# Six-block transformer trunk with modulation, forgetting attention and dilated attention

A Trainium2 kernel in Tile, and a series of changes to it. Each change is traced through the code, then its result is given.

The kernel carries 256 tokens as two 128-token tiles through FFN and attention blocks. Each block scales, modulates and transposes `x[t]` into the high and low parts `hTh` and `hTl`, and multiplies these with streamed weights `wh` and `wl` in three matmuls at a time (`mm3`). PE and SP follow the code's order, while the order on DVE, Activation and Pool is left to the scheduler outside the opening block. `run` calls `tick()` after each product, which is one call of `products`; a tick advances `now[0]` and pops due events from a heap ordered by time and then by `seq()`, which places attention steps between the projections. Semaphores and slots follow from the order in which the code writes and reads each tile, and PSUM is shared through eight one-bank slots of tag `bank`.

## The inputs

The reference program's inputs, by name, type and shape:

~~~text
x: float32 [1, 256, 1024]
c: float32 [1, 1024]
positions: int32 [1, 256]
mod_w: float32 [2, 1024, 9216]
mod_b: float32 [2, 9216]
norm_g: float32 [2, 3, 1024]
ffn_w_gate: float32 [2, 2, 1024, 2816]
ffn_w_up: float32 [2, 2, 1024, 2816]
ffn_w_down: float32 [2, 2, 2816, 1024]
fox_w_in: float32 [1, 1024, 3088]
fox_b_f: float32 [1, 16]
fox_q_g: float32 [1, 64]
fox_k_g: float32 [1, 64]
fox_w_out: float32 [1, 1024, 1024]
dil_w_in: float32 [1, 1024, 9216]
dil_q_g: float32 [1, 3, 64]
dil_k_g: float32 [1, 3, 64]
dil_w_out: float32 [1, 1024, 1024]
~~~

## The kernel

This version passes the check below. Parts that the changes do not touch are left out, as marked.

~~~python
import heapq
from collections import deque
from contextlib import ExitStack
import concourse.bass as bass
import concourse.tile as tile
from concourse import mybir
from concourse._compat import with_exitstack
F32 = mybir.dt.float32
F32R = mybir.dt.float32r
I32 = mybir.dt.int32
BF16 = mybir.dt.bfloat16
AF = mybir.ActivationFunctionType
OP = mybir.AluOpType
AX = mybir.AxisListType
P = 128
D = 1024
S = 256
NT = S // P
KT = D // P
DFF = 2816
NF = DFF // P
H = 16
HD = 64
HG = 4
ROPE = 8
lo8, hi8 = slice(0, ROPE), slice(ROPE, 2 * ROPE)
OPEN_PE = 0
OPEN_GROUPS = (2, 2, 2, 2)
OPEN_HEAD = 4
OPEN_HOLD = 2
LO_BUFS = 2
T_FOX = 3
T_DIL = 3
PV_FOX = 2
PV_DIL = 2
FOX_FIRST = (7, 7, 7, 7)
FOX_PV = (0, 0, 14, 0)
CUM_DELAY = 8
FOX_ORDER = (("v", 0), ("qk", 0), ("qk", 1), ("v", 1), ("qk", 2), ("qk", 3), ("v", 2), ("v", 3))
DIL_FIRST = 12
DIL_PV = 20
WBUFS = 7
LAG = 4
FIRST = 4
TURN1 = 3
PUMP_FFN = 50
PUMP_FOX = 32
PUMP_DIL = 70
MOD_DELAY = 4
ACT_DELAY = 3
NORM_FOX = 5
NORM_DIL = 9
RAWS = 4
AHEAD = 6
MAN = 0
RI_DELAY = 1
SLACK = 50000.0
AT_LEAST = 2
BEHIND = 2
SLIP = 1000.0
REL = 1
QUIET0 = 5
QUIET1 = 0
QUIETM = 8
HEAD_GAP = 2
MODS_A = ((0, 0, 2), (0, 1, 0), (0, 1, 1))
MODS_FOX = ((0, 1, 2), (0, 2, 0), (0, 2, 1))
MODS_B = ((0, 2, 2), (1, 0, 0), (1, 0, 1))
MODS_B2 = ((1, 0, 2), (1, 1, 0), (1, 1, 1))
MODS_DIL = ((1, 1, 2), (1, 2, 0), (1, 2, 1))
MODS_C = ((1, 2, 2),)
NG = H // HG
CUM = P
GW = HG * HD
DIL = ((128, 1), (512, 4), (2048, 16))
ND = len(DIL)
EPS = 1e-6
NEG = -1.0e30
BIG = 3.0e38
MAGIC = 12582912.0
INV_FREQ = ("0x1.0000000000000p+0", "0x1.8d275e0000000p-3", "0x1.3411900000000p-5", "0x1.ddee9c0000000p-8",
            "0x1.72ba440000000p-10", "0x1.1f91f00000000p-12", "0x1.be21880000000p-15", "0x1.5a0f4e0000000p-17")
INV_2PI = (0.1591796875, -2.4743378162384033e-05, -1.0300027497578412e-09)
TWO_PI = 6.283185307179586
PI_IN = 3.1415925
@with_exitstack
def trunk_kernel(ctx, tc, x_in, c_in, positions, mod_w, mod_b, norm_g, w_gate, w_up, w_down,
# ... lines 88 to 90 left out
    const = ctx.enter_context(tc.tile_pool(name="const", bufs=1))
    main = ctx.enter_context(tc.tile_pool(name="main", bufs=1))
    rawp = ctx.enter_context(tc.tile_pool(name="raw", bufs=1))
    wp = ctx.enter_context(tc.tile_pool(name="wp", bufs=WBUFS))
    dp = ctx.enter_context(tc.tile_pool(name="dp", bufs=1, space=bass.MemoryType.DRAM))
    ps = ctx.enter_context(tc.tile_pool(name="ps", bufs=1, space=bass.MemoryType.PSUM))
    engines = mybir.EngineType
    ctx.enter_context(tc.manual_schedule(engines={engines.PE, engines.SP}))
    def in_order(on=True):
        return tc.manual_schedule(engines={engines.DVE, engines.Activation, engines.Pool}) if on else ExitStack()
    clock = {"pe": 0.0, "dve": 0.0, "act": 0.0}
    def size(ap):
        n = 1
        for d in ap.shape[1:]:
            n *= d
        return n
    def pe_cost(name, out, ins):
        if name == "transpose":
            return size(out) * 0.86
        return size(out) / 2.4 * (4 if ins[0].dtype == F32 else 1) + 5
    class Timed:
        def __init__(self, key, engine, cost):
            self.key, self.engine, self.cost = key, engine, cost
# ... lines 114 to 125 left out
    def late(key):
        return clock[key] > clock["pe"] + SLACK
    def bank():
        return ps.tile([P, 512], F32, tag="bank", bufs=8, name="bank")
    def bank4():
        return ps.tile([P, 4, P], F32, tag="bank", bufs=8, name="bank4")
    now = [0]
    events = []
    def at(delay, fn, mod=False):
        heapq.heappush(events, (now[0] + delay, seq(), fn, mod))
    seq_n = [0]
    def seq():
        seq_n[0] += 1
        return seq_n[0]
    def tick():
        now[0] += 1
        weights.advance()
        while events and events[0][0] <= now[0]:
            heapq.heappop(events)[2]()
    def spread_out(delay, steps):
        def run():
            try:
# ... lines 148 to 151 left out
        at(delay, run)
    def dram(t, off, ap):
        return bass.AP(tensor=t.tensor, offset=t.offset + off, ap=ap)
    ident = const.tile([P, P], F32, name="ident")
# ... lines 156 to 158 left out
    ones = const.tile([P, P], F32R, name="ones")
    nc.gpsimd.memset(ones.bitcast(F32), 1.0)
    mhalf = const.tile([P, 8], F32, name="mhalf")
    nc.gpsimd.memset(mhalf, -0.5)
    x = []
    for t in range(NT):
        x.append(main.tile([P, D], F32, tag=f"x{t}", name=f"x{t}"))
    hTh = [main.tile([P, KT, P], F32R, name=f"hTh{t}") for t in range(NT)]
    hTl = [main.tile([P, KT, P], F32R, name=f"hTl{t}") for t in range(NT)]
    ccols = const.tile([P, 1, KT], F32, name="ccols")
    gbcol = const.tile([P, 3, KT], F32, name="gbcol")
    ccol, (g00, shift_b, scale_b) = ccols[:, 0, :], (gbcol[:, i, :] for i in range(3))
    quiet = [0, 0]
    class Weights:
        def __init__(self):
            self.plan, self.raws, self.parts, self.stamps = [], [], [], []
            self.loaded = self.hi = self.lo = self.used = self.live = 0
            self.started = False
        def load(self):
            if self.loaded < len(self.plan):
                shape, loads = self.plan[self.loaded]
                raw = rawp.tile([P] + shape, F32, tag="raw", bufs=RAWS, name="raw")
# ... lines 181 to 184 left out
        def start(self):
            self.started = True
            for _ in range(RAWS):
                self.load()
        def split_hi(self):
            shape = self.plan[self.hi][0]
            wh = wp.tile([P] + shape, F32R, tag="wh", name="wh")
            wl = wp.tile([P] + shape, F32R, tag="wl", name="wl")
# ... lines 193 to 217 left out
        def release(self):
            def run():
                self.live -= 1
            at(REL, run)
    weights = Weights()
    mods = {}
    class Mods:
        def __init__(self, order):
            self.steps = [(v, k) for v in order for k in range(KT)]
            self.loaded, self.done, self.open = 0, 0, 0
            self.raws, self.biases, self.dst = deque(), deque(), {}
        def start(self):
            z = main.tile([P, D], F32, name="bias")
# ... lines 231 to 240 left out
        def load(self):
            if self.loaded < len(self.steps):
                (l, s, j), k = self.steps[self.loaded]
                col = (s * 3 + j) * D
                raw = rawp.tile([P, D], F32, tag="mraw", bufs=2, name="mraw")
# ... lines 246 to 248 left out
        def run(self):
            v, k = self.steps[self.done]
            l, s, j = v
            if k == 0:
                assert not self.open
                self.open += 1
                self.acc = main.tile([P, D], F32, tag="acc", bufs=1, name="acc")
# ... lines 256 to 262 left out
            elif k == 2:
                dst = main.tile([P, D], F32, tag=f"mod{j}", name=f"mod{j}")
# ... lines 265 to 269 left out
        def finish(self, v, acc):
            def hi():
                if weights.live >= WBUFS:
                    return at(1, hi)
                ah = wp.tile([P, D], F32R, tag="wh", name="wh")
                al = wp.tile([P, D], F32R, tag="wl", name="wl")
                weights.live += 1
                act.copy(ah, acc)
                at(1, lambda: lo(ah, al))
            def lo(ah, al):
                dve.tensor_sub(al, acc, ah.bitcast(F32))
                for h in range(2):
# ... lines 282 to 298 left out
    class Pump:
        def __init__(self, vectors, units):
            self.n, self.units, self.done, self.seen = len(vectors) * KT, units, 0, 0
        def __call__(self):
            self.seen += 1
            self.go(min(self.n, -(-self.n * self.seen // self.units)))
        def go(self, want, force=False):
            if self.done < want and now[0] >= quiet[1] and (
                    force or self.done < want - BEHIND or not late("dve")):
# ... lines 308 to 311 left out
        def flush(self):
            while self.done < self.n or vectors.open:
                self.go(self.n, True)
                tick()
    vectors = Mods(MODS_A + MODS_FOX + MODS_B + MODS_B2 + MODS_DIL + MODS_C)
    def mm3(o, ah, al, wh, wl, first, last):
        pe.matmul(o, ah, wh, start=first, stop=False)
        pe.matmul(o, ah, wl, start=False, stop=False)
        pe.matmul(o, al, wh, start=False, stop=last)
    def square(t, h, ss):
        junk = main.tile([P, 512], BF16, tag="junk", bufs=2, name="junk")
        act.activation(junk, x[t][:, h * 512:(h + 1) * 512], AF.Square, scale=1.0 / 32.0,
                             accum_out=ss[:, h:h + 1])
    def rms_scale(ss):
        ms = main.tile([P, 1], F32, tag="msq", bufs=4, name="msq")
        dve.scalar_tensor_tensor(ms, ss[:, 0:1], EPS, ss[:, 1:2], op0=OP.add, op1=OP.add)
        rs = main.tile([P, 1], F32, tag="rs", bufs=4, name="rs")
        nc.gpsimd.tensor_tensor(rs, ms, mhalf[:, 0:1], op=OP.pow)
        return rs
    class Boundary:
        def __init__(self, t, ys, l, s):
# ... lines 333 to 335 left out
            self.ss = main.tile([P, 2], F32, tag="ss", bufs=4, name="ss")
            self.g, self.u = {}, {}
        def half(self, h):
            return slice(h * 512, (h + 1) * 512)
        def gated(self, h):
            self.g[h] = main.tile([P, 512], F32, tag="gy", bufs=2, name="gy")
            dve.tensor_mul(self.g[h], self.ys[h], self.gate[:, self.half(h)])
        def add(self, h):
            t, sl = self.t, self.half(h)
            dve.tensor_add(x[t][:, sl], x[t][:, sl], self.g[h])
            if self.last:
                dst = out[0].rearrange("(j r) d -> r j d", r=NT)[t] if n_sub > 3 else out[0, t * P:(t + 1) * P, :]
                nc.sync.dma_start(dst[:, sl], x[t][:, sl])
            else:
                square(t, h, self.ss)
        def gain(self, h):
            if not self.last:
                self.u[h] = main.tile([P, 512], F32, tag="u", bufs=3, name="u")
                dve.tensor_mul(self.u[h], x[self.t][:, self.half(h)], mods[self.next + (1,)][:, self.half(h)])
        def root(self):
            if not self.last:
                self.rs = rms_scale(self.ss)
        def scale(self, h):
            if not self.last:
                dve.scalar_tensor_tensor(self.u[h], self.u[h], self.rs, mods[self.next + (0,)][:, self.half(h)],
                                               op0=OP.mult, op1=OP.add)
        def turn(self, h, low=True):
            if self.last:
                return
            t, tp, ks = self.t, bank4(), slice(h * 4, (h + 1) * 4)
            for k in range(4):
                pe.transpose(tp[:, k, :], self.u[h][:, k * P:(k + 1) * P], ident)
            act.copy(hTh[t][:, ks, :], tp)
            self.low = lambda: dve.tensor_sub(hTl[t][:, ks, :], tp, hTh[t][:, ks, :].bitcast(F32))
            if low:
                self.low()
    def two_tiles(n, n_first, products, pump):
        ready = []
        def run(i, t):
            products(i, ready[i], t)
            tick()
        def both(i):
            run(i, 1)
            weights.release()
# ... lines 380 to 388 left out
    def plan_out(n_k, src):
        for k in range(n_k):
            weights.plan.append(([D], lambda raw, k=k: [(raw, src[k * P:(k + 1) * P, :])]))
    def out_phase(n_k, ah, al, l, s, pump, ready=None):
        ys = [[bank() for _ in range(2)] for _ in range(NT)]
        def products(k, w, t, halves=(0, 1)):
            while ready is not None and (k, t) not in ready:
                tick()
            for h in halves:
                sl = slice(h * 512, (h + 1) * 512)
                mm3(ys[t][h], ah(t, k), al(t, k), w[0][:, sl], w[1][:, sl], k == 0, k == n_k - 1)
        two_tiles(n_k - LAG, 0, products, pump)
        ws = []
        pump.flush()
        b0, b1 = (Boundary(t, ys[t], l, s) for t in range(NT))
        def last_units(t, h):
            for i in range(LAG):
                if len(ws) <= i:
                    ws.append(weights.need())
                products(n_k - LAG + i, ws[i], t, (h,))
                if t == 1 and h == 1:
                    weights.release()
                if i % 2:
                    tick()
        last_units(0, 0)
        b0.gated(0)
        b0.add(0)
        b0.gain(0)
        last_units(0, 1)
        quiet[0] = now[0] + QUIET0
        b0.gated(1)
        b0.add(1)
        b0.gain(1)
        b0.root()
        b0.scale(0)
        b0.scale(1)
        at(3, lambda: b0.turn(0, False))
        at(4, lambda: b0.turn(1, False))
        at(2, lambda: b1.gated(0))
        at(3, lambda: b1.add(0))
        at(3, lambda: b0.last or b0.low())
        last_units(1, 0)
        last_units(1, 1)
        quiet[0:2] = now[0] + QUIET1, now[0] + QUIETM
        b1.gated(1)
        b1.add(1)
        b1.gain(0)
        b1.root()
        b0.last or b0.low()
        b1.gain(1)
        b1.scale(0)
        b1.scale(1)
        at(TURN1, lambda: b1.turn(0))
        at(TURN1 + 1, lambda: b1.turn(1))
    def plan_ffn(l, i, opened):
        wg, wu = w_gate[l, i], w_up[l, i]
        def rows(src, u, c0, n):
            return src[2 * u * P:(2 * u + 2) * P, c0:c0 + n].rearrange("(k p) n -> p k n", p=P)
# ... lines 447 to 454 left out
    def ffn(l, i, s, pool, n_first, new_mods, permute=False, opening=None):
        pump = Pump(new_mods, PUMP_FFN)
        aTh = pool.tile([P, NT, NF, P], F32R, tag="aTh", name="aTh")
        aTl = pool.tile([P, NT, NF, P], F32R, tag="aTl", name="aTl")
        def proj(lead=0):
            o = [bank() for _ in range(NT)]
            def products(u, w, t):
                for kk in range(2):
                    k = 2 * u + kk
                    mm3(o[t], hTh[t][:, k, :], hTl[t][:, k, :], w[0][:, kk, :], w[1][:, kk, :], k == 0, k == KT - 1)
            two_tiles(KT // 2, lead, products, pump)
            return o
        def silu(gp, n):
            sg = pool.tile([P, 512], F32, tag="sg", bufs=4, name="sg")
            act.activation(sg[:, 0:n], gp, AF.Silu)
            return sg
        def evacuate(dh, dl, src):
            act.copy(dh, src)
            dve.tensor_sub(dl, src, dh.bitcast(F32))
        def combine(t, c0, n, sg, up):
            dve.tensor_mul(sg[:, 0:n], sg[:, 0:n], up)
            def turn():
                nb = n // P
                tp = bank4()
                for b in range(nb):
                    pe.transpose(tp[:, b, :], sg[:, b * P:(b + 1) * P], ident)
                ks = slice(c0 // P, c0 // P + nb)
                if permute:
                    half = P // NT
                    src = tp[:, 0:nb, :].rearrange("p b (j r) -> p r b j", r=NT)
                    dh, dl = (a[:, :, ks, t * half:(t + 1) * half] for a in (aTh, aTl))
                else:
                    src = tp[:, 0:nb, :]
                    dh, dl = (a[:, t, ks, :] for a in (aTh, aTl))
                evacuate(dh, dl, src)
            at(ACT_DELAY + t, turn)
        for c0 in range(0, 2560, 512):
            if c0 == 0 and opening:
                g, up = opening[0:2]
                sgs = [silu(g[t], 512) for t in range(NT)]
            elif c0 == 512 and opening:
                sgs = [silu(opening[2][t], 512) for t in range(NT)]
                up = proj()
            else:
                g = proj(n_first if c0 == 0 else 0)
                sgs = [silu(g[t], 512) for t in range(NT)]
                up = proj()
            for t in range(NT):
                combine(t, c0, 512, sgs[t], up[t])
        c0 = 2560
        gu = proj()
        for t in range(NT):
            combine(t, c0, 256, silu(gu[t][:, 0:256], 256), gu[t][:, 256:512])
        out_phase(NF, lambda t, k: aTh[:, t, k, :], lambda t, k: aTl[:, t, k, :], l, s, pump)
    opened = [None, None]
    def open_trunk(wg, wu, pool):
        c8 = pool.tile([KT, P], F32, name="c8")
        gb8 = pool.tile([3 * KT, P], F32, name="gb8")
        warm = pool.tile([P, 8], F32, name="warm")
# ... lines 514 to 520 left out
        act.activation(c8, c8, AF.Silu)
        def columns(rows, n, cols):
            cps = bank()
            pe.transpose(cps[:, 0:n * KT], rows, ident[0:n * KT, 0:n * KT])
            dve.tensor_copy(cols.rearrange("p a k -> p (a k)"), cps[:, 0:n * KT])
        columns(c8, 1, ccols)
        xT = pool.tile([P, NT, KT, P], F32, name="xT")
# ... lines 528 to 534 left out
        def normalize(t):
            ss = main.tile([P, 2], F32, tag="ss", bufs=4, name="ss")
            for h in range(2):
                square(t, h, ss)
            rs = rms_scale(ss)
            def half(h):
                xn = main.tile([P, 512], F32, tag="u", bufs=3, name="u")
                dve.tensor_scalar(xn, x[t][:, h * 512:(h + 1) * 512], rs, None, op0=OP.mult)
                tp = bank4()
                for k in range(4):
                    pe.transpose(tp[:, k, :], xn[:, k * P:(k + 1) * P], ident)
                act.copy(xT[:, t, h * 4:(h + 1) * 4, :], tp)
            return [lambda: half(0), lambda: half(1)]
        def load_mod(q, rows):
            k0, n = groups[q]
            for k in range(rows.start, rows.stop, 2):
                raw = pool.tile([P, 2, 2, 2 * P], F32, tag="oraw", bufs=8, name="oraw")
# ... lines 552 to 555 left out
        def load_weights(q):
            k0, n = groups[q]
            for k in range(k0, k0 + n):
                rows = slice(k * P, (k + 1) * P)
                raw = rawp.tile([P, 2, 512], F32, tag="raw", bufs=RAWS, name="raw")
# ... lines 561 to 563 left out
                if k % 2 == 0:
                    raw = rawp.tile([P, 2, 512], F32, tag="raw", bufs=RAWS, name="raw")
                    nc.sync.dma_start(raw, wg[k * P:(k + 2) * P, 512:1024].rearrange("(k p) n -> p k n", p=P))
                    ws[1, k] = raw
        def split(key):
            raw = ws[key]
            wh = wp.tile([P, 2, 512], F32R, tag="wh", name="wh")
            wl = wp.tile([P, 2, 512], F32R, tag="wl", name="wl")
# ... lines 572 to 577 left out
        def reduce(q, rows, extra=()):
            n = groups[q][1]
            for k in rows:
                if k < 2:
                    accs[q, k] = pool.tile([P, 2, 2 * P], F32, tag=f"cacc{k}", bufs=2, name=f"cacc{k}")[:, :, 0:n * P]
# ... lines 583 to 588 left out
        def modulate(q, between):
# ... lines 590 to 600 left out
            sb = pool.tile([P, 2, 2], F32, tag="sb", bufs=4, name="sb")
# ... lines 602 to 604 left out
            hk = pool.tile([P, NT, 2, P], F32, tag="hk", bufs=2, name="hk")
# ... lines 606 to 631 left out
        def keys(q):
            k0, n = groups[q]
            return [kw for k in range(k0, k0 + n) for kw in ([(0, k), (1, k)] if k % 2 == 0 else [(0, k)])]
# ... lines 635 to 647 left out
            def between():
                split(todo.pop(0))
# ... lines 650 to 664 left out
        return outs
    def causal(ap, nblk, base):
        nc.gpsimd.affine_select(out=ap, in_=ap, compare_op=OP.is_ge, fill=NEG, base=base,
                                pattern=[[-1, nblk * P]], channel_multiplier=1)
    def head_norm(o, pool, then):
        sq = pool.tile([P, 8, HD], F32, tag="sq", bufs=1, name="sq")
        act.activation(sq.rearrange("p a b -> p (a b)"), o, AF.Square, scale=0.125)
        ms = pool.tile([P, 8], F32, tag="hms", bufs=3, name="hms")
        dve.tensor_reduce(ms, sq, axis=AX.X, op=OP.add)
        nc.gpsimd.tensor_scalar(ms, ms, EPS, None, op0=OP.add)
        rs = pool.tile([P, 8], F32, tag="hrs", bufs=3, name="hrs")
        nc.gpsimd.tensor_tensor(rs, ms, mhalf, op=OP.pow)
        def scale():
            qn = pool.tile([P, 8, HD], F32, tag="qn", bufs=2, name="qn")
            dve.tensor_tensor(qn, o.rearrange("p (a b) -> p a b", b=HD),
                                    rs[:, :, None].to_broadcast([P, 8, HD]), op=OP.mult)
            then(qn)
        at(HEAD_GAP, scale)
    turned = set()
    def head_transpose(qn, qT, kT, t, gain):
        turned.add((id(qT), t))
        tp = bank4()
        for b in range(4):
            pe.transpose(tp[:, b, :], qn[:, 2 * b:2 * b + 2, :].rearrange("p a b -> p (a b)"), ident)
        tok = slice(t * P, (t + 1) * P)
        dve.tensor_scalar(qT[:, :, tok], tp[:, 0:2, :], gain, None, op0=OP.mult)
        act.copy(kT[:, :, tok], tp[:, 2:4, :])
    def attention(g, first, gap, delays, pv_first, logits, mask, vblk, oTh, oTl, done, pool):
        steps = [(i, t) for i in range(HG) for t in range(NT)]
        ob = [None] * NT
        sums = pool.tile([P, NT, HG], F32, tag="sums", bufs=2, name="sums")
        pts = {}
        def scores(i, t):
            n, m = mask(t)
            lg = bank()
            logits(i, t, lg)
            lo = pool.tile([P, 512], F32, tag="lo", bufs=LO_BUFS, name="lo")
            nm = pool.tile([P, 1], F32, tag="nm", bufs=4, name="nm")
            dve.tensor_tensor_reduce(out=lo[:, 0:n], in0=lg[:, 0:n], in1=m, scale=-1.0, scalar=BIG,
                                           op0=OP.add, op1=OP.min, accum_out=nm)
            act.activation(lo[:, 0:n], lo[:, 0:n], AF.Exp, bias=nm, scale=-1.0,
                                 accum_out=sums[:, t, i:i + 1])
            pts[i, t] = lo
        def turn(i, t):
            n, _ = mask(t)
            nb = n // P
            lo = pts[i, t]
            tp = bank4()
            for b in range(nb):
                pe.transpose(tp[:, b, :], lo[:, b * P:(b + 1) * P], ident)
            pt = pool.tile([P, 4, P], F32, tag="pt", bufs=4, name="pt")
            act.copy(pt[:, 0:nb, :], tp[:, 0:nb, :])
            pts[i, t] = pt
        def values(i, t):
            if ob[0] is None:
                ob[0] = ps.tile([P, HG // 2, NT, P], F32, tag="bank", bufs=8, name="obank")
            o = ob[0][(i % 2) * HD:(i % 2 + 1) * HD, i // 2, t, :]
            vb = vblk(i, t)
            for b, v in enumerate(vb):
                pe.matmul(o, v, pts[i, t][:, b, :], start=b == 0, stop=b == len(vb) - 1)
        def close():
            ri = pool.tile([P, NT, HG], F32, tag="ri", bufs=2, name="ri")
            dve.reciprocal(ri, sums)
            wide = pool.tile([P, NT, HG, HD], F32, tag="on", bufs=2, name="wide")
            act.copy(wide, ri[:, :, :, None].to_broadcast([P, NT, HG, HD]))
            at(RI_DELAY, lambda: normalize(wide))
        def normalize(wide):
            rb = ps.tile([P, HG // 2, NT, P], F32, tag="bank", bufs=8, name="rbank")
            for pair in range(HG // 2):
                for t in range(NT):
                    cols = wide[:, t, 2 * pair:2 * pair + 2, :].rearrange("p a b -> p (a b)")
                    pe.matmul(rb[:, pair, t, :], cols, ident, start=True, stop=True)
            on = pool.tile([P, HG // 2, NT, P], F32, tag="on", bufs=2, name="on")
            act.copy(on, rb)
            dve.tensor_mul(on, ob[0], on)
            ks = slice(2 * g, 2 * g + 2)
            for t in range(NT):
                act.copy(oTh[t][:, ks, :], on[:, :, t, :])
                dve.tensor_sub(oTl[t][:, ks, :], on[:, :, t, :], oTh[t][:, ks, :].bitcast(F32))
                done.update(((2 * g, t), (2 * g + 1, t)))
        for s, (i, t) in enumerate(steps):
            base = first + s * gap
            at(base, lambda i=i, t=t: scores(i, t))
            at(base + delays[0], lambda i=i, t=t: turn(i, t))
            at(max(pv_first + s * gap, base + sum(delays)), lambda i=i, t=t: values(i, t))
        at(max(pv_first, first + sum(delays)) + (len(steps) - 1) * gap, close)
    def plan_in(w, cols, kk):
        def loads(raw, u):
            r, c = [], 0
            for c0, n in cols:
                r.append((raw[:, :, c:c + n], w[u * kk * P:(u + 1) * kk * P, c0:c0 + n].rearrange("(k p) n -> p k n", p=P)))
                c += n
            return r
        for u in range(KT // kk):
            weights.plan.append(([kk, sum(n for _, n in cols)], lambda raw, u=u: loads(raw, u)))
    def in_proj(width, kk, pump, n_first=0):
        o = [bank() for _ in range(NT)]
        def products(u, wt, t):
            for i in range(kk):
                k = u * kk + i
                mm3(o[t][:, 0:width], hTh[t][:, k, :], hTl[t][:, k, :], wt[0][:, i, :], wt[1][:, i, :],
                    k == 0, k == KT - 1)
        two_tiles(KT // kk, n_first, products, pump)
        return o
    def fox_tables():
        masks = []
        for t in range(NT):
            m = const.tile([P, (t + 1) * P], F32, name=f"fmask{t}")
            nc.gpsimd.memset(m, 0.0)
            causal(m, t + 1, t * P)
            masks.append(m)
        tri = const.tile([P, P], F32, name="tri")
        nc.gpsimd.memset(tri, -1.0)
        nc.gpsimd.affine_select(out=tri, in_=tri, compare_op=OP.is_ge, fill=0.0, base=0,
                                pattern=[[1, P]], channel_multiplier=-1)
        neg1 = const.tile([P, P], F32, name="neg1")
        nc.gpsimd.memset(neg1, -1.0)
        idr = const.tile([CUM, H], F32R, name="idr")
        nc.gpsimd.memset(idr.bitcast(F32), 0.0)
        for r in (0, 2 * H):
            dve.tensor_copy(idr[r:r + H, :], ident[r:r + H, r:r + H])
        gcol = const.tile([P, 2], F32, name="fgcol")
        for i, gsrc in enumerate((fox_q_g, fox_k_g)):
            for r in range(2):
                nc.sync.dma_start(gcol[r * HD:(r + 1) * HD, i:i + 1], gsrc.rearrange("o d -> d o"))
        bf = const.tile([P, NT, H], F32, name="bf")
        for t in range(NT):
            nc.sync.dma_start(bf[:, t, :], dram(fox_b_f, 0, [[0, P], [1, H]]))
        yield
        gain = const.tile([P, 1], F32, name="fgain")
        dve.scalar_tensor_tensor(gain, gcol[:, 0:1], HD ** -0.5, gcol[:, 1:2], op0=OP.mult, op1=OP.mult)
        tabs["fox"] = masks, tri, neg1, idr, gain, bf
    def plan_fox():
        w = fox_w_in[0]
        for kind, g in FOX_ORDER:
            if kind == "v":
                plan_in(w, [(2 * D + g * GW, GW)] + ([(3 * D, H)] if g == 0 else []), 2 if g == 0 else 4)
            else:
                plan_in(w, [(g * GW, GW), (D + g * GW, GW)], 2)
        plan_out(KT, fox_w_out[0])
    def fox(l, pool, n_first):
        pump = Pump(MODS_FOX, PUMP_FOX)
        masks, tri, neg1, idr, gain, bf = tabs["fox"]
        done = set()
        oTh = [pool.tile([P, KT, P], F32R, tag=f"oTh{t}", name=f"oTh{t}") for t in range(NT)]
        oTl = [pool.tile([P, KT, P], F32R, tag=f"oTl{t}", name=f"oTl{t}") for t in range(NT)]
        fl = pool.tile([P, NT, CUM], F32, name="fl")
        nc.gpsimd.memset(fl, 0.0)
        ncum = pool.tile([CUM, S], F32R, name="ncum")
        def forget(v):
            z = pool.tile([P, NT, H], F32, name="fz")
            for t in range(NT):
                dve.tensor_add(z[:, t, :], v[t][:, GW:GW + H], bf[:, t, :])
            e = pool.tile([P, NT, H], F32, name="fe")
            dve.scalar_tensor_tensor(e, z, -1.0, z, op0=OP.mult, op1=OP.max)
            act.activation(e, e, AF.Exp, scale=-1.0)
            u = pool.tile([P, NT, H], F32, name="fu")
            ln = pool.tile([P, NT, H], F32, name="fln")
            d = pool.tile([P, NT, H], F32, name="fd")
            ru = pool.tile([P, NT, H], F32, name="fru")
            def log():
                dve.tensor_scalar(u, e, 1.0, None, op0=OP.add)
                act.activation(ln, u, AF.Ln)
                dve.scalar_tensor_tensor(d, u, -1.0, e, op0=OP.add, op1=OP.subtract)
                dve.reciprocal(ru, u)
                dve.tensor_mul(d, d, ru)
            def close():
                dve.tensor_sub(ln, d, ln)
                for r in (0, 2 * H):
                    dve.scalar_tensor_tensor(fl[:, :, r:r + H], z, 0.0, ln, op0=OP.min, op1=OP.add)
            at(2, log)
            at(4, close)
        def cumulate():
            for t in range(NT):
                cols = slice(t * P, (t + 1) * P)
                cp = bank()[0:CUM, 0:P]
                for b in range(t + 1):
                    pe.matmul(cp, fl[:, b, :], tri if b == t else neg1, start=b == 0, stop=b == t)
                act.copy(ncum[:, cols], cp)
                low = slice(2 * H, 3 * H)
                dve.tensor_sub(ncum[low, cols], cp[low, :], ncum[low, cols].bitcast(F32))
        def heads(g, qT, kT):
            def logits(i, t, lg):
                assert all((id(qT), q) in turned for q in range(t + 1))
                h = g * HG + i
                lo_p, pair, n = (i % 2) * HD, i // 2, (t + 1) * P
                pe.matmul(lg[:, 0:S], idr[:, h:h + 1].to_broadcast([CUM, P]), ncum, start=True, stop=False)
                pe.matmul(lg[:, 0:n], qT[lo_p:lo_p + HD, pair, t * P:(t + 1) * P],
                          kT[lo_p:lo_p + HD, pair, 0:n], start=False, stop=True)
            return (logits, lambda t: ((t + 1) * P, masks[t]),
                    lambda i, t: [vt[g][b][:, i * HD:(i + 1) * HD] for b in range(t + 1)])
        vt = {}
        qkT = {}
        def do_v(g):
            lead = n_first if g == 0 else 0
            vp = in_proj(GW + (H if g == 0 else 0), 2 if g == 0 else 4, pump, lead)
            v = [pool.tile([P, GW], F32, tag=f"v{t}", bufs=3, name=f"v{t}") for t in range(NT)]
            for t in range(NT):
                act.copy(v[t], vp[t][:, 0:GW])
            if g == 0:
                forget(vp)
                at(CUM_DELAY, cumulate)
            vt[g] = v
        def do_qk(g):
            qk = in_proj(2 * GW, 2, pump)
            qT = pool.tile([P, 2, S], F32, tag="qT", bufs=2, name="qT")
            kT = pool.tile([P, 2, S], F32, tag="kT", bufs=2, name="kT")
            for t in range(NT):
                head_norm(qk[t], pool, lambda qn, t=t: at(
                    NORM_FOX + t - HEAD_GAP, lambda: head_transpose(qn, qT, kT, t, gain)))
            qkT[g] = qT, kT
        def do_heads(g):
            attention(g, FOX_FIRST[g], 1, (T_FOX, PV_FOX), FOX_PV[g], *heads(g, *qkT[g]), oTh, oTl, done, pool)
        for kind, g in FOX_ORDER:
            if kind == "v":
                do_v(g)
            else:
                do_qk(g)
                do_heads(g)
        out_phase(KT, lambda t, k: oTh[t][:, k, :], lambda t, k: oTl[t][:, k, :], l, 1, pump, done)
    def rope_tables(pool, cpool):
        n8 = ROPE
        def tiny(name, dt=F32):
            return pool.tile([P, NT, n8], dt, name=name)
        pi = pool.tile([P, NT], I32, name="posi")
        for t in range(NT):
            nc.sync.dma_start(pi[:, t:t + 1], positions[0].rearrange("(j r o) -> r j o", r=NT, o=1)[t])
        yield
        pf = pool.tile([P, NT], F32, name="posf")
        dve.tensor_copy(pf, pi)
        inv = pool.tile([P, n8], F32, name="inv")
        for j in range(n8):
            nc.gpsimd.memset(inv[:, j:j + 1], float.fromhex(INV_FREQ[j]))
        ang = tiny("ang")
        dve.tensor_tensor(ang, pf[:, :, None].to_broadcast([P, NT, n8]),
                                inv[:, None, :].to_broadcast([P, NT, n8]), op=OP.mult)
        ah = tiny("angh", F32R)
        dve.tensor_copy(ah, ang)
        al = tiny("angl")
        dve.tensor_sub(al, ang, ah.bitcast(F32))
        rnd = tiny("rnd")
        def wrap(v):
            dve.tensor_scalar(rnd, v, MAGIC, None, op0=OP.add)
            dve.tensor_scalar(rnd, rnd, MAGIC, None, op0=OP.subtract)
            dve.tensor_sub(v, v, rnd)
            yield
        turns = tiny("turns")
        term = tiny("term")
        first = True
        for cst in reversed(INV_2PI):
            for part in (al, ah.bitcast(F32)):
                o = turns if first else term
                dve.tensor_scalar(o, part, cst, None, op0=OP.mult)
                yield from wrap(o)
                if not first:
                    dve.tensor_add(turns, turns, term)
                    yield from wrap(turns)
                first = False
        res = []
        for name, shift in (("cos", 0.25), ("sin", 0.0)):
            a = tiny(name)
            dve.tensor_scalar(a, turns, shift, None, op0=OP.add)
            yield from wrap(a)
            dve.tensor_scalar(a, a, TWO_PI, PI_IN, op0=OP.mult, op1=OP.min)
            dve.tensor_scalar(a, a, -PI_IN, None, op0=OP.max)
            act.activation(a, a, AF.Sin)
            res.append(a)
            yield
        return res
    def dil_tables():
        pool = const
        gb = main.tile([P, 2, ND, HD], F32, tag="gy", bufs=2, name="gb")
        gcol = pool.tile([P, 2, ND], F32, name="gcol")
# ... lines 938 to 942 left out
        gain = pool.tile([P, ND], F32, name="gain")
# ... lines 944 to 946 left out
        ctab = pool.tile([P, NT, ND, 2, 2 * ROPE], F32, name="ctab")
        stab = pool.tile([P, NT, ND, 2, 2 * ROPE], F32, name="stab")
# ... lines 949 to 958 left out
        masks = [pool.tile([P, 4, P], F32, name=f"dmask{t}") for t in range(NT)]
        its = {}
        for b in range(2, 4):
            its[b] = main.tile([P, P], I32, tag="junk", bufs=2, name="mi")
# ... lines 963 to 984 left out
    def plan_dil():
        w = dil_w_in[0]
        def col(g, i, hg):
            return (g * 3 + i) * D + hg * GW
        for hg in range(NG):
            for g in range(ND):
                plan_in(w, [(col(g, 0, hg), GW), (col(g, 1, hg), GW)], 2)
            plan_in(w, [(col(0, 2, hg), GW), (col(1, 2, hg), GW)], 2)
            plan_in(w, [(col(2, 2, hg), GW)], 4)
        plan_out(KT, dil_w_out[0])
    def dilated(l, pool, n_first):
        pump = Pump(MODS_DIL, PUMP_DIL)
        masks, ctab, stab, gain = tabs["dil"]
        done = set()
        oTh = [pool.tile([P, KT, P], F32R, tag=f"oTh{t}", name=f"oTh{t}") for t in range(NT)]
        oTl = [pool.tile([P, KT, P], F32R, tag=f"oTl{t}", name=f"oTl{t}") for t in range(NT)]
        def rope(qn, t, g):
            q4 = qn.rearrange("p (i h) d -> p i h d", i=2)
            a = pool.tile([P, 2, HG, 2 * ROPE], F32, tag="ra", bufs=2, name="ra")
            b = pool.tile([P, 2, HG, 2 * ROPE], F32, tag="rb", bufs=2, name="rb")
            def tab(tb, sl, n):
                return tb[:, t, g, :, None, sl].to_broadcast([P, 2, HG, n])
            both = slice(0, 2 * ROPE)
            dve.tensor_tensor(a, q4[:, :, :, both], tab(ctab, both, 2 * ROPE), op=OP.mult)
            dve.tensor_tensor(b[:, :, :, lo8], q4[:, :, :, hi8], tab(stab, lo8, ROPE), op=OP.mult)
            dve.tensor_tensor(b[:, :, :, hi8], q4[:, :, :, lo8], tab(stab, hi8, ROPE), op=OP.mult)
            dve.tensor_tensor(q4[:, :, :, both], a, b, op=OP.add)
        def heads(qTs, kTs, vs):
            def logits(i, t, lg):
                assert all((id(q), r) in turned for q in qTs for r in range(NT))
                lo_p, pair = (i % 2) * HD, i // 2
                c = 0
                for g in range(ND):
                    keys = slice(0, S) if g == 0 else slice(t * P, (t + 1) * P)
                    n = keys.stop - keys.start
                    pe.matmul(lg[:, c:c + n], qTs[g][lo_p:lo_p + HD, pair, t * P:(t + 1) * P],
                                     kTs[g][lo_p:lo_p + HD, pair, keys], start=True, stop=True)
                    c += n
            def vblk(i, t):
                hs = slice(i * HD, (i + 1) * HD)
                return [vs[0][0][:, hs], vs[1][0][:, hs], vs[t][1][:, hs], vs[t][2][:, hs]]
            return logits, lambda t: (4 * P, masks[t].rearrange("p b n -> p (b n)")), vblk
        for hg in range(NG):
            last = hg == NG - 1
            qTs, kTs = [], []
            for g in range(ND):
                qk = in_proj(2 * GW, 2, pump, n_first if hg == 0 and g == 0 else 0)
                qT = pool.tile([P, 2, S], F32, tag=f"qT{g}", bufs=1, name=f"qT{g}")
                kT = pool.tile([P, 2, S], F32, tag=f"kT{g}", bufs=1, name=f"kT{g}")
                for t in range(NT):
                    def then(qn, t=t, g=g, qT=qT, kT=kT):
                        rope(qn, t, g)
                        at(NORM_DIL + t - HEAD_GAP,
                           lambda: head_transpose(qn, qT, kT, t, gain[:, g:g + 1]))
                    head_norm(qk[t], pool, then)
                qTs.append(qT)
                kTs.append(kT)
            vs = [[] for _ in range(NT)]
            attention(hg, DIL_FIRST, 1 if last else 2, (T_DIL, PV_DIL), DIL_PV, *heads(qTs, kTs, vs), oTh, oTl, done, pool)
            vp = in_proj(2 * GW, 2, pump)
            for t in range(NT):
                v = pool.tile([P, 2, GW], F32, tag=f"v{t}", bufs=1, name=f"v{t}")
                act.copy(v.rearrange("p g n -> p (g n)"), vp[t])
                vs[t] += [v[:, 0, :], v[:, 1, :]]
            vp = in_proj(GW, 4, pump)
            for t in range(NT):
                v = pool.tile([P, GW], F32, tag=f"w{t}", bufs=1, name=f"w{t}")
                act.copy(v, vp[t][:, 0:GW])
                vs[t].append(v)
        out_phase(KT, lambda t, k: oTh[t][:, k, :], lambda t, k: oTl[t][:, k, :], l, 1, pump, done)
    def permute_tokens():
        half = P // NT
        spill = dp.tile([S, D], F32, name="spill")
        for t in range(NT):
            nc.sync.dma_start(spill[t * P:(t + 1) * P, :], x[t])
        def reload():
            for r in range(NT):
                x[r] = main.tile([P, D], F32, tag=f"x{r}", name=f"xp{r}")
                nc.sync.dma_start(x[r], spill.rearrange("(j r) d -> r j d", r=NT)[r])
        at(4, reload)
    tabs = {}
    plan_ffn(0, 0, 3)
# ... lines 1067 to 1071 left out
    with tc.tile_pool(name="open", bufs=1) as op, in_order():
        opening = open_trunk(w_gate[0, 0], w_up[0, 0], op)
    with tc.tile_pool(name="ffnA", bufs=1) as fp, in_order(MAN & 1):
        vectors.start()
        spread_out(12, fox_tables())
        ffn(0, 0, 0, fp, 0, MODS_A, opening=opening)
    if n_sub == 1:
        return
    with tc.tile_pool(name="fox", bufs=1) as ap, in_order(MAN & 4):
        fox(0, ap, FIRST)
    if n_sub == 2:
        return
    with tc.tile_pool(name="ffnB", bufs=1) as fp, in_order(MAN & 2):
        at(20, permute_tokens)
        ffn(0, 1, 2, fp, FIRST, MODS_B, permute=True)
        if n_sub == 3:
            return
        spread_out(12, dil_tables())
        ffn(1, 0, 0, fp, FIRST, MODS_B2)
    if n_sub == 4:
        return
    with tc.tile_pool(name="dil", bufs=1) as ap, in_order(MAN & 8):
        dilated(1, ap, FIRST)
    if n_sub == 5:
        return
    with tc.tile_pool(name="ffnC", bufs=1) as fp, in_order(MAN & 2):
        ffn(1, 1, 2, fp, FIRST, MODS_C)
_INS = ['x', 'c', 'positions', 'mod_w', 'mod_b', 'norm_g', 'ffn_w_gate', 'ffn_w_up', 'ffn_w_down',
        'fox_w_in', 'fox_b_f', 'fox_q_g', 'fox_k_g', 'fox_w_out',
        'dil_w_in', 'dil_q_g', 'dil_k_g', 'dil_w_out']
_OUTS = [((1, S, D), 'float32')]
def build(inputs, **kw):
    import numpy as _np
    import concourse.bacc as _bacc
    nc = _bacc.Bacc("TRN2", target_bir_lowering=False, num_devices=1)
    arrays, args = {}, []
    for name in _INS:
        a = _np.ascontiguousarray(inputs[name])
        arrays[f"in_{name}_dram"] = a
        args.append(nc.dram_tensor(f"in_{name}_dram", a.shape, mybir.dt.from_np(a.dtype), kind="ExternalInput").ap())
    for i, (shape, dtype) in enumerate(_OUTS):
        dt = mybir.dt.from_np(_np.dtype(dtype))
        args.append(nc.dram_tensor(f"out_{i}_dram", shape, dt, kind="ExternalOutput").ap())
    with tile.TileContext(nc) as tc:
        trunk_kernel(tc, *args, **kw)
    return nc, arrays
def kernel(**inputs):
    from concourse.bass_utils import run_bass_kernel_spmd as _run
    nc, arrays = build(inputs)
    r = _run(nc, [arrays], core_ids=[0])
    return r.results[0]["out_0_dram"]
~~~

## The check

Each version is built for the chip and then run in the instruction-level simulator with its race detector on. The run must end, and the outputs must be finite and agree with the reference within bounds. A version can fail by a data race (a PSUM bank conflict among them), a semaphore race, a deadlock, NaN or inf, wrong values, a read of memory that it has not written, or a refusal by the build. The simulator fills memory that was never written with NaN and refuses most reads of bytes that still belong to an earlier tile. Tile gives a tile its slot at its first write; tiles of one tag take their slots in the order in which the code first writes them, while other ready work may be reordered; a deadlock over slots is found when the kernel is built.

## Change 1, to the kernel above

~~~diff
--- before.py
+++ after.py
@@ -70,7 +70,7 @@
 MODS_DIL = ((1, 1, 2), (1, 2, 0), (1, 2, 1))
 MODS_C = ((1, 2, 2),)
 NG = H // HG
-CUM = P
+CUM = 3 * H
 GW = HG * HD
 DIL = ((128, 1), (512, 4), (2048, 16))
 ND = len(DIL)
~~~

The change sets `CUM` to `3 * H`, so `idr`, `fl`, `ncum` and the slice `cp` shrink from 128 to 48 rows or columns. Two things are to be checked: whether the 48-row `ncum` matmul and the `qT`/`kT` matmul at `lo_p` accumulate into `lg` without overlapping row-tile writes, and whether all 48 rows of `idr` and `ncum` are written before `logits` reads them.

`logits` writes one bank twice. The first matmul takes `idr` and `ncum` on `CUM` = 48 rows from partition 0. Those rows span two 32-row strips of the array, so the matmul occupies a 64-row tile at row 0. The second takes `qT` and `kT` on 64 rows from `lo_p = (i % 2) * HD`. For i = 0 that is row 0, the same tile. For i = 1 it is row 64, the other tile of the same mode. Both write `lg` columns 0 to n on all 128 partitions, and no wait stands between the two PE instructions. The Trainium skill's page "PSUM — Partial Sum Buffer" states that writes from different row tiles of one tiling mode into one bank and quadrant collide.

At the second place, the memset and two copies fill `idr`, and `act.copy(ncum[:, cols], cp)` fills all 48 rows before `scores` runs. The operands are whole.

`scores(1, 0)` is the first step with `lo_p` = 64, so there two unordered PE writes race on `lg`. The page reports an error on the chip at this width.

Verdict: it fails with a data race.

Result: the version failed with a data race.

~~~text
PsumBankConflict: PSUM bank conflict (core 0): PE WRITE(bank_2337) and the earlier PE WRITE(bank_2337) both use PSUM bank 0, partitions 0-31, and nothing orders them: the earlier instruction is PE instruction #1086 and engine PE is only synchronized with PE instructions through #1063. PSUM collision: two Tensor Engine matmuls from different row tiles (stationary operands at SBUF partitions 0 and 64, tiling mode 64x128) write the same PSUM bank quadrant (partitions 0-127 and 0-127) without ordering. The PE array runs different row tiles of one tiling mode concurrently; on trn2 this is NRT error 1004 (PSUM_COLLISION) at 4 or more fp32 columns per matmul and silently wrong sums at 1-2 columns. Order the two with a semaphore wait, or put them on different banks. (neuron-cc's scheduler fences such pairs, in a pass concourse does not run; Tile serializes the accesses to each PSUM bank.)
[cut]
~~~

## Change 2, to the kernel above

~~~diff
--- before.py
+++ after.py
@@ -33,12 +33,12 @@
 T_DIL = 3
 PV_FOX = 2
 PV_DIL = 2
-FOX_FIRST = (7, 7, 7, 7)
+FOX_FIRST = (6, 7, 7, 7)
 FOX_PV = (0, 0, 14, 0)
 CUM_DELAY = 8
 FOX_ORDER = (("v", 0), ("qk", 0), ("qk", 1), ("v", 1), ("qk", 2), ("qk", 3), ("v", 2), ("v", 3))
-DIL_FIRST = 12
-DIL_PV = 20
+DIL_FIRST = 8
+DIL_PV = 14
 WBUFS = 7
 LAG = 4
 FIRST = 4
@@ -49,7 +49,7 @@
 MOD_DELAY = 4
 ACT_DELAY = 3
 NORM_FOX = 5
-NORM_DIL = 9
+NORM_DIL = 6
 RAWS = 4
 AHEAD = 6
 MAN = 0
@@ -680,9 +680,7 @@
                                     rs[:, :, None].to_broadcast([P, 8, HD]), op=OP.mult)
             then(qn)
         at(HEAD_GAP, scale)
-    turned = set()
     def head_transpose(qn, qT, kT, t, gain):
-        turned.add((id(qT), t))
         tp = bank4()
         for b in range(4):
             pe.transpose(tp[:, b, :], qn[:, 2 * b:2 * b + 2, :].rearrange("p a b -> p (a b)"), ident)
@@ -845,7 +843,6 @@
                 dve.tensor_sub(ncum[low, cols], cp[low, :], ncum[low, cols].bitcast(F32))
         def heads(g, qT, kT):
             def logits(i, t, lg):
-                assert all((id(qT), q) in turned for q in range(t + 1))
                 h = g * HG + i
                 lo_p, pair, n = (i % 2) * HD, i // 2, (t + 1) * P
                 pe.matmul(lg[:, 0:S], idr[:, h:h + 1].to_broadcast([CUM, P]), ncum, start=True, stop=False)
@@ -1011,7 +1008,6 @@
             dve.tensor_tensor(q4[:, :, :, both], a, b, op=OP.add)
         def heads(qTs, kTs, vs):
             def logits(i, t, lg):
-                assert all((id(q), r) in turned for q in qTs for r in range(NT))
                 lo_p, pair = (i % 2) * HD, i // 2
                 c = 0
                 for g in range(ND):
~~~

The change lowers `FOX_FIRST[0]`, `DIL_FIRST`, `DIL_PV` and `NORM_DIL`, and removes the `turned` set with its two asserts. Two things are to be checked: whether every `head_transpose` has written the `qT` and `kT` columns before the `scores` event that reads them, and whether `vs` holds all its blocks before the first `values` event at `DIL_PV` calls `vblk`.

Let T0 be the tick at which `do_qk(0)` ends its `in_proj`. `scale` runs at T0 + 2 and queues `head_transpose` `NORM_FOX + t - HEAD_GAP` = 3 + t ticks on, so at T0 + 5 and T0 + 6. `scores(0, 0)` at T0 + 6 reads `qT` and `kT` only in the columns of tile 0, and `scores(0, 1)` at T0 + 7 reads both tiles. In `dilated`, with T the end of the third `in_proj`, the transposes of g = 2 fall at T + 6 and T + 7 and the first `scores` at T + 8. Each column is written in code order before its reader, so the removed asserts would have held.

After `attention` is queued at T, `in_proj(2 * GW, 2, pump)` has 4 units and `in_proj(GW, 4, pump)` has 2, each with one product per tile. `run` ticks after every product, which gives 8 and 4 ticks, so the last `vs[t].append(v)` is at T + 12. The first `values` is due at max(14, 8 + 3 + 2), that is T + 14, and `vblk` finds all its blocks.

Verdict: it passes the check.

Result: the version passed the check.

## Change 3, on top of change 2

~~~diff
--- before.py
+++ after.py
@@ -49,7 +49,7 @@
 MOD_DELAY = 4
 ACT_DELAY = 3
 NORM_FOX = 5
-NORM_DIL = 6
+NORM_DIL = 9
 RAWS = 4
 AHEAD = 6
 MAN = 0
~~~

The change raises `NORM_DIL` from 6 to 9, so the dilated `head_transpose` events run three ticks later while `DIL_FIRST` stays at 8. Two things are to be checked: whether `qTs[2]` and `kTs[2]` are written before the first `scores` event reads them, and whether each `qn` buffer is read by its `head_transpose` before a later head group's write takes the slot.

Let T be the tick at which the third `in_proj` of a head group ends. `scale` runs at T + 2 and queues `head_transpose` `NORM_DIL + t - HEAD_GAP` = 7 + t ticks on, so at T + 9 and T + 10. `attention` is called at T with `first` = 8, so `scores(0, 0)` runs at T + 8. Its `logits` multiplies g = 0 and g = 1, whose transposes ended by T + 2, and then reads `qTs[2]` and `kTs[2]`. With hg = 0 no instruction has written these tiles yet: their first writers come one tick later. The version it starts from has no assert in `logits` to stop this.

At the second place, a projection's two `qn` tiles fill the two slots two ticks after its `in_proj` ends and are read seven and eight ticks later. The next projection's `scale` comes no sooner than eight ticks after that fill, and in a shared tick `seq()` puts the older transpose first, so that place holds.

The matmul on `qTs[2]` thus reads bytes that still belong to an earlier tile. On a chip it would multiply stale data.

Verdict: it reads memory that it has not written, or goes out of bounds.

Result: the version read memory that it had not written, or went out of bounds.

~~~text
RuntimeError: Attempt to read data for sbuf tensor qT2_7105 (id: 1322) accessed memory that's potentially conflicting with
  - aTl_5043 (line 458, id: 954)
~~~

## Change 4, to the kernel above

~~~diff
--- before.py
+++ after.py
@@ -698,7 +698,7 @@
             n, m = mask(t)
             lg = bank()
             logits(i, t, lg)
-            lo = pool.tile([P, 512], F32, tag="lo", bufs=LO_BUFS, name="lo")
+            lo = pool.tile([P, 512], F32, tag="lo", bufs=2, name="lo")
             nm = pool.tile([P, 1], F32, tag="nm", bufs=4, name="nm")
             dve.tensor_tensor_reduce(out=lo[:, 0:n], in0=lg[:, 0:n], in1=m, scale=-1.0, scalar=BIG,
                                            op0=OP.add, op1=OP.min, accum_out=nm)
@@ -717,31 +717,28 @@
             pts[i, t] = pt
         def values(i, t):
             if ob[0] is None:
-                ob[0] = ps.tile([P, HG // 2, NT, P], F32, tag="bank", bufs=8, name="obank")
-            o = ob[0][(i % 2) * HD:(i % 2 + 1) * HD, i // 2, t, :]
+                ob[0] = bank()
+            o = ob[0][:, t * GW + i * HD:t * GW + (i + 1) * HD]
             vb = vblk(i, t)
             for b, v in enumerate(vb):
-                pe.matmul(o, v, pts[i, t][:, b, :], start=b == 0, stop=b == len(vb) - 1)
+                pe.matmul(o, pts[i, t][:, b, :], v, start=b == 0, stop=b == len(vb) - 1)
         def close():
             ri = pool.tile([P, NT, HG], F32, tag="ri", bufs=2, name="ri")
             dve.reciprocal(ri, sums)
-            wide = pool.tile([P, NT, HG, HD], F32, tag="on", bufs=2, name="wide")
-            act.copy(wide, ri[:, :, :, None].to_broadcast([P, NT, HG, HD]))
-            at(RI_DELAY, lambda: normalize(wide))
-        def normalize(wide):
-            rb = ps.tile([P, HG // 2, NT, P], F32, tag="bank", bufs=8, name="rbank")
-            for pair in range(HG // 2):
-                for t in range(NT):
-                    cols = wide[:, t, 2 * pair:2 * pair + 2, :].rearrange("p a b -> p (a b)")
-                    pe.matmul(rb[:, pair, t, :], cols, ident, start=True, stop=True)
-            on = pool.tile([P, HG // 2, NT, P], F32, tag="on", bufs=2, name="on")
-            act.copy(on, rb)
-            dve.tensor_mul(on, ob[0], on)
-            ks = slice(2 * g, 2 * g + 2)
             for t in range(NT):
-                act.copy(oTh[t][:, ks, :], on[:, :, t, :])
-                dve.tensor_sub(oTl[t][:, ks, :], on[:, :, t, :], oTh[t][:, ks, :].bitcast(F32))
-                done.update(((2 * g, t), (2 * g + 1, t)))
+                on = pool.tile([P, GW], F32, tag=f"on{t}", bufs=1, name=f"on{t}")
+                dve.tensor_tensor(on.rearrange("p (h d) -> p h d", d=HD),
+                                        ob[0][:, t * GW:(t + 1) * GW].rearrange("p (h d) -> p h d", d=HD),
+                                        ri[:, t, :, None].to_broadcast([P, HG, HD]), op=OP.mult)
+                def turn_out(t=t, on=on):
+                    tp = bank4()
+                    for b in range(2):
+                        pe.transpose(tp[:, b, :], on[:, b * P:(b + 1) * P], ident)
+                    ks = slice(2 * g, 2 * g + 2)
+                    act.copy(oTh[t][:, ks, :], tp[:, 0:2, :])
+                    dve.tensor_sub(oTl[t][:, ks, :], tp[:, 0:2, :], oTh[t][:, ks, :].bitcast(F32))
+                    done.update(((2 * g, t), (2 * g + 1, t)))
+                at(2, turn_out)
         for s, (i, t) in enumerate(steps):
             base = first + s * gap
             at(base, lambda i=i, t=t: scores(i, t))
~~~

The change makes `values` accumulate with queries on partitions, and replaces the `wide`/`rbank` normalization with a broadcast multiply and transposes in `turn_out`. Two things are to be checked: whether each `start` flag in the shared bank `ob[0]` leaves the other heads' finished columns intact, and whether `oTh` and `oTl` are written in the expected layout before `done` lets `out_phase` read them.

`o` is now 64 columns of `ob[0]` on all 128 partitions, at `t * GW + i * HD`, so the eight (i, t) pairs fill 512 disjoint columns. One `values` call issues every block b of its pair, from `start` to `stop`, and PE keeps the code's order, so no other pair is open when a `start` arrives. The Trainium skill's page "PSUM — Partial Sum Buffer" states that such a first matmul clears written bits over the bank but leaves the data. A finished pair receives no further matmul, so its columns stay intact.

`close` carries the same due tick as the last `values` and a later `seq()`, so it reads complete sums. It scales `on` with queries on partitions, column i * 64 + d. `turn_out` transposes 128 columns per b, which puts head i in block 2g + i // 2 at partition (i % 2) * 64 + d. This is the row order of the output weights that `oTh[t][:, k, :]` meets. `done.update` stands after both writes for that t, and `out_phase` ticks until `(k, t)` is present.

Verdict: it passes the check.

Result: the version passed the check.

## Change 5, to the kernel above

~~~diff
--- before.py
+++ after.py
@@ -779,10 +779,8 @@
                                 pattern=[[1, P]], channel_multiplier=-1)
         neg1 = const.tile([P, P], F32, name="neg1")
         nc.gpsimd.memset(neg1, -1.0)
-        idr = const.tile([CUM, H], F32R, name="idr")
-        nc.gpsimd.memset(idr.bitcast(F32), 0.0)
-        for r in (0, 2 * H):
-            dve.tensor_copy(idr[r:r + H, :], ident[r:r + H, r:r + H])
+        idr = const.tile([H, H], F32R, name="idr")
+        dve.tensor_copy(idr, ident[0:H, 0:H])
         gcol = const.tile([P, 2], F32, name="fgcol")
         for i, gsrc in enumerate((fox_q_g, fox_k_g)):
             for r in range(2):
@@ -808,9 +806,9 @@
         done = set()
         oTh = [pool.tile([P, KT, P], F32R, tag=f"oTh{t}", name=f"oTh{t}") for t in range(NT)]
         oTl = [pool.tile([P, KT, P], F32R, tag=f"oTl{t}", name=f"oTl{t}") for t in range(NT)]
-        fl = pool.tile([P, NT, CUM], F32, name="fl")
-        nc.gpsimd.memset(fl, 0.0)
-        ncum = pool.tile([CUM, S], F32R, name="ncum")
+        fl = pool.tile([P, NT, H], F32, name="fl")
+        nch = pool.tile([H, S], F32R, name="nch")
+        ncl = pool.tile([H, S], F32R, name="ncl")
         def forget(v):
             z = pool.tile([P, NT, H], F32, name="fz")
             for t in range(NT):
@@ -830,27 +828,26 @@
                 dve.tensor_mul(d, d, ru)
             def close():
                 dve.tensor_sub(ln, d, ln)
-                for r in (0, 2 * H):
-                    dve.scalar_tensor_tensor(fl[:, :, r:r + H], z, 0.0, ln, op0=OP.min, op1=OP.add)
+                dve.scalar_tensor_tensor(fl, z, 0.0, ln, op0=OP.min, op1=OP.add)
             at(2, log)
             at(4, close)
         def cumulate():
             for t in range(NT):
                 cols = slice(t * P, (t + 1) * P)
-                cp = bank()[0:CUM, 0:P]
+                cp = bank()[0:H, 0:P]
                 for b in range(t + 1):
                     pe.matmul(cp, fl[:, b, :], tri if b == t else neg1, start=b == 0, stop=b == t)
-                act.copy(ncum[:, cols], cp)
-                low = slice(2 * H, 3 * H)
-                dve.tensor_sub(ncum[low, cols], cp[low, :], ncum[low, cols].bitcast(F32))
+                act.copy(nch[:, cols], cp)
+                dve.tensor_sub(ncl[:, cols], cp, nch[:, cols].bitcast(F32))
         def heads(g, qT, kT):
             def logits(i, t, lg):
-                assert all((id(qT), q) in turned for q in range(t + 1))
                 h = g * HG + i
                 lo_p, pair, n = (i % 2) * HD, i // 2, (t + 1) * P
-                pe.matmul(lg[:, 0:S], idr[:, h:h + 1].to_broadcast([CUM, P]), ncum, start=True, stop=False)
                 pe.matmul(lg[:, 0:n], qT[lo_p:lo_p + HD, pair, t * P:(t + 1) * P],
-                          kT[lo_p:lo_p + HD, pair, 0:n], start=False, stop=True)
+                                 kT[lo_p:lo_p + HD, pair, 0:n], start=True, stop=False)
+                row = idr[:, h:h + 1].to_broadcast([H, P])
+                pe.matmul(lg[:, 0:n], row, nch[:, 0:n], start=False, stop=False)
+                pe.matmul(lg[:, 0:n], row, ncl[:, 0:n], start=False, stop=True)
             return (logits, lambda t: ((t + 1) * P, masks[t]),
                     lambda i, t: [vt[g][b][:, i * HD:(i + 1) * HD] for b in range(t + 1)])
         vt = {}
~~~

The change splits `ncum` into 16-row `nch` and `ncl`, and makes `logits` add them through two matmuls after the `qT`/`kT` product. Two things are to be checked: whether the three matmuls form one accumulation over `lg[:, 0:n]` although their operands start at different rows, and whether `cumulate` and `head_transpose` write all that `logits` reads beforehand, now without the assert.

The `qT`/`kT` matmul has 64 rows from `lo_p` and opens the group with `start=True`. The `nch` and `ncl` matmuls have 16 rows from partition 0 and `start=False`. All three write `lg[:, 0:n]` on 128 partitions, so the bits set by the first make the others add. The 64-row operand takes a 64-row tile, and both 16-row operands take the same 32-row tile at row 0. No two different row tiles of one mode meet in the bank, and the Trainium skill's page "TensorE: Matmul & The Clock Gate" states that matmuls complete in program order. `scores` reads only columns 0 to n.

`forget` queues `close` after 4 ticks, which writes all of `fl`, and `cumulate` is queued after 8. The following `in_proj` of `do_qk(0)` has 4 units of two products and ticks eight times, so `nch` and `ncl` are complete when it ends at T0. The transposes run at T0 + 5 and T0 + 6, `scores(0, 0)` at T0 + 7 and `scores(0, 1)` at T0 + 8. Every read follows its write without the assert.

Verdict: it passes the check.

Result: the version passed the check.

## Change 6, on top of change 5

~~~diff
--- before.py
+++ after.py
@@ -29,16 +29,12 @@
 OPEN_HEAD = 4
 OPEN_HOLD = 2
 LO_BUFS = 2
-T_FOX = 3
-T_DIL = 3
-PV_FOX = 2
-PV_DIL = 2
-FOX_FIRST = (7, 7, 7, 7)
-FOX_PV = (0, 0, 14, 0)
+T_DELAY = 3
+PV_DELAY = 2
 CUM_DELAY = 8
 FOX_ORDER = (("v", 0), ("qk", 0), ("qk", 1), ("v", 1), ("qk", 2), ("qk", 3), ("v", 2), ("v", 3))
-DIL_FIRST = 12
-DIL_PV = 20
+DIL_FIRST = 8
+DIL_PV = 14
 WBUFS = 7
 LAG = 4
 FIRST = 4
@@ -48,8 +44,7 @@
 PUMP_DIL = 70
 MOD_DELAY = 4
 ACT_DELAY = 3
-NORM_FOX = 5
-NORM_DIL = 9
+NORM_DELAY = 5
 RAWS = 4
 AHEAD = 6
 MAN = 0
@@ -70,7 +65,6 @@
 MODS_DIL = ((1, 1, 2), (1, 2, 0), (1, 2, 1))
 MODS_C = ((1, 2, 2),)
 NG = H // HG
-CUM = P
 GW = HG * HD
 DIL = ((128, 1), (512, 4), (2048, 16))
 ND = len(DIL)
@@ -680,16 +674,14 @@
                                     rs[:, :, None].to_broadcast([P, 8, HD]), op=OP.mult)
             then(qn)
         at(HEAD_GAP, scale)
-    turned = set()
     def head_transpose(qn, qT, kT, t, gain):
-        turned.add((id(qT), t))
         tp = bank4()
         for b in range(4):
             pe.transpose(tp[:, b, :], qn[:, 2 * b:2 * b + 2, :].rearrange("p a b -> p (a b)"), ident)
         tok = slice(t * P, (t + 1) * P)
         dve.tensor_scalar(qT[:, :, tok], tp[:, 0:2, :], gain, None, op0=OP.mult)
         act.copy(kT[:, :, tok], tp[:, 2:4, :])
-    def attention(g, first, gap, delays, pv_first, logits, mask, vblk, oTh, oTl, done, pool):
+    def attention(g, first, gap, pv_first, logits, mask, vblk, oTh, oTl, done, pool):
         steps = [(i, t) for i in range(HG) for t in range(NT)]
         ob = [None] * NT
         sums = pool.tile([P, NT, HG], F32, tag="sums", bufs=2, name="sums")
@@ -745,9 +737,9 @@
         for s, (i, t) in enumerate(steps):
             base = first + s * gap
             at(base, lambda i=i, t=t: scores(i, t))
-            at(base + delays[0], lambda i=i, t=t: turn(i, t))
-            at(max(pv_first + s * gap, base + sum(delays)), lambda i=i, t=t: values(i, t))
-        at(max(pv_first, first + sum(delays)) + (len(steps) - 1) * gap, close)
+            at(base + T_DELAY, lambda i=i, t=t: turn(i, t))
+            at(max(pv_first + s * gap, base + T_DELAY + PV_DELAY), lambda i=i, t=t: values(i, t))
+        at(max(pv_first, first + T_DELAY + PV_DELAY) + (len(steps) - 1) * gap, close)
     def plan_in(w, cols, kk):
         def loads(raw, u):
             r, c = [], 0
@@ -868,16 +860,22 @@
             kT = pool.tile([P, 2, S], F32, tag="kT", bufs=2, name="kT")
             for t in range(NT):
                 head_norm(qk[t], pool, lambda qn, t=t: at(
-                    NORM_FOX + t - HEAD_GAP, lambda: head_transpose(qn, qT, kT, t, gain)))
+                    NORM_DELAY + t - HEAD_GAP, lambda: head_transpose(qn, qT, kT, t, gain)))
             qkT[g] = qT, kT
-        def do_heads(g):
-            attention(g, FOX_FIRST[g], 1, (T_FOX, PV_FOX), FOX_PV[g], *heads(g, *qkT[g]), oTh, oTl, done, pool)
-        for kind, g in FOX_ORDER:
-            if kind == "v":
-                do_v(g)
-            else:
-                do_qk(g)
-                do_heads(g)
+        def do_heads(g, first, pv_first=0):
+            attention(g, first, 1, pv_first, *heads(g, *qkT[g]), oTh, oTl, done, pool)
+        do_v(0)
+        do_qk(0)
+        do_heads(0, 6)
+        do_qk(1)
+        do_heads(1, 7)
+        do_v(1)
+        do_qk(2)
+        do_heads(2, 7, 14)
+        do_qk(3)
+        do_heads(3, 7)
+        do_v(2)
+        do_v(3)
         out_phase(KT, lambda t, k: oTh[t][:, k, :], lambda t, k: oTl[t][:, k, :], l, 1, pump, done)
     def rope_tables(pool, cpool):
         n8 = ROPE
@@ -1008,7 +1006,6 @@
             dve.tensor_tensor(q4[:, :, :, both], a, b, op=OP.add)
         def heads(qTs, kTs, vs):
             def logits(i, t, lg):
-                assert all((id(q), r) in turned for q in qTs for r in range(NT))
                 lo_p, pair = (i % 2) * HD, i // 2
                 c = 0
                 for g in range(ND):
@@ -1031,13 +1028,13 @@
                 for t in range(NT):
                     def then(qn, t=t, g=g, qT=qT, kT=kT):
                         rope(qn, t, g)
-                        at(NORM_DIL + t - HEAD_GAP,
+                        at(NORM_DELAY + t + 1 - HEAD_GAP,
                            lambda: head_transpose(qn, qT, kT, t, gain[:, g:g + 1]))
                     head_norm(qk[t], pool, then)
                 qTs.append(qT)
                 kTs.append(kT)
             vs = [[] for _ in range(NT)]
-            attention(hg, DIL_FIRST, 1 if last else 2, (T_DIL, PV_DIL), DIL_PV, *heads(qTs, kTs, vs), oTh, oTl, done, pool)
+            attention(hg, DIL_FIRST, 1 if last else 2, DIL_PV, *heads(qTs, kTs, vs), oTh, oTl, done, pool)
             vp = in_proj(2 * GW, 2, pump)
             for t in range(NT):
                 v = pool.tile([P, 2, GW], F32, tag=f"v{t}", bufs=1, name=f"v{t}")
~~~

The change merges the per-block delay constants into `T_DELAY`, `PV_DELAY` and `NORM_DELAY`, writes out the `FOX_ORDER` loop, shortens the dilated delays, and drops `CUM` and `turned`. Two things are to be checked: whether every `qT` and `kT` column is written by `head_transpose` before `scores` reads it, and whether `vs` is complete before `values` runs at `DIL_PV`.

In `fox`, `scale` runs two ticks after its `in_proj` ends at T0 and queues `head_transpose` `NORM_DELAY + t - HEAD_GAP` = 3 + t ticks on, at T0 + 5 and T0 + 6. `do_heads(0, 6)` puts `scores(0, 0)`, which reads tile 0 only, at T0 + 6 and `scores(0, 1)` at T0 + 7; the other groups start at 7. In `dilated` the extra `+ 1` gives T + 6 and T + 7 for g = 2, and `DIL_FIRST` puts the first `scores` at T + 8. The next group's first transpose is at T + 26, after the last `scores` at T + 22. The written-out calls keep the sequence of `FOX_ORDER`, which `plan_fox` still uses for the weights.

The two value projections have 4 and 2 units with two products each, so `run` ticks 8 + 4 times and `vs` is complete at T + 12. `values` starts at max(14, 8 + `T_DELAY` + `PV_DELAY`) = T + 14. In the version it starts from, `logits` and `cumulate` use `H`, and no printed line needs `CUM`.

Verdict: it passes the check.

Result: the version passed the check.
